# A change to a kernel

A Trainium2 kernel in raw Bass. Each change is traced through the code before it is run; then its result is given, and at the end why.

## The inputs

From the reference program:

~~~python
D_MODEL = 1024
BATCH = 1
SEQ = 256
DEPTH = 1
PLE_DIM = 256
SGU_CHUNK = 128
SGU_GROUPS = 8
SGU_WIDTH = D_MODEL
SGU_GROUP_DIM = SGU_WIDTH // SGU_GROUPS
ATT_HEADS = 16
HEAD_DIM = 64
ATT_WIDTH = ATT_HEADS * HEAD_DIM
MOBA_BLOCK = 256
MOBA_TOPK = 3
Q_CHUNK = 64
REL_BUCKETS = 32
REL_MAX_DIST = 1024
D_FF = 4 * D_MODEL
EPS = 1e-6
SPLITS = (SGU_WIDTH, SGU_WIDTH, ATT_WIDTH, ATT_WIDTH, ATT_WIDTH, D_MODEL, D_MODEL)
IN_COLS = sum(SPLITS)
_gather_blocks = jax.vmap(jax.vmap(lambda blocks, idx: blocks[idx]))
SSD_HEAD_DIM = 64
D_SSD = D_MODEL
SSD_HEADS = D_SSD // SSD_HEAD_DIM
SSD_GROUPS = 2
SSD_STATE = 128
CONV_K = 4
SSD_CHUNK = 128
CONV_CH = D_SSD + 2 * SSD_GROUPS * SSD_STATE
ATTN_HEAD_DIM = 64
D_ATTN = D_MODEL
ATTN_Q_HEADS = D_ATTN // ATTN_HEAD_DIM
ATTN_KV_HEADS = 2
Q_PER_KV = ATTN_Q_HEADS // ATTN_KV_HEADS
D_KV = ATTN_KV_HEADS * ATTN_HEAD_DIM
WINDOW = 128
ATTN_SCALE = ATTN_HEAD_DIM ** -0.5
D_MIX = D_SSD + D_ATTN
MOE_GROUPS = 8
TOP_K = 2
def setup_inputs(seed=0):
    out = dict(first_inputs(seed))
    for name, value in second_inputs(seed + 1).items():
        if name != "x":
            out[name + "_2"] = value
    return out
def setup_inputs(seed=0):
    import zlib
    import numpy as np
    out = dict(_drawn_inputs(seed))
    spreads = {}
    factors = {'ln_v_g': 3.988,
     'ln_v_b': 6.666,
     'norm_ple_g': 5.083,
     'conv_b_2': 2.727,
     'd_skip_2': 6.491,
     'ssd_norm_2': 3.778,
     'attn_sinks_2': 5.111,
     'attn_norm_2': 2.793,
     'norm_ffn_2': 4.178,
     'norm_final_2': 2.818}
    for name, (base, spread) in spreads.items():
        noise = np.random.default_rng([zlib.crc32(name.encode()), seed]).standard_normal(out[name].shape)
        drawn = base * np.exp(spread * noise) if base else spread * noise
        out[name] = __import__('jax').numpy.asarray(drawn.astype(out[name].dtype))
    for name, factor in factors.items():
        out[name] = (out[name] * factor).astype(out[name].dtype)
    return out
~~~

## The kernel

This version passes the check below. Parts that the changes do not touch are left out, as marked.

~~~python
from contextlib import ExitStack
import math
import numpy as np
import concourse.bass as bass
from concourse import mybir
F32 = mybir.dt.float32
F32R = mybir.dt.float32r
I32 = mybir.dt.int32
ALU = mybir.AluOpType
ACT = mybir.ActivationFunctionType
AX_X = mybir.AxisListType.X
P = 128
D = 1024
S = 256
MT = S // P
KT = D // P
# ... lines 17 to 25 left out
NE, EG = 64, 8
# ... lines 27 to 34 left out
Q_SCALE = DH ** -0.5
# ... lines 36 to 59 left out
def program(nc, x_in, p_in, norm_mix_g, w_in, w_sgu, b_sgu, ln_v_g, ln_v_b, rel_bias, w_out, norm_ffn_g,
# ... lines 61 to 81 left out
    with ExitStack() as ctx:
        def sb(name, shape, dt=F32):
            return ctx.enter_context(nc.sbuf_tensor(name, shape, dt))
        def sem(name):
            return ctx.enter_context(nc.semaphore(name))
# ... lines 87 to 96 left out
        h_hi, heT, pick_r, pick_g, put, gates_seen, hT = in_turn(
            [("h_hi", [P, KT, S], F32R)],
            [("heT", [P, 4, P], F32), ("pick", [P, MT, 4, SLOTS], F32R), ("pick_g", [P, MT, 4, SLOTS], F32),
             ("put", [P, MT, P], F32R), ("gates_seen", [P, S], F32)],
            [("hT", [P, KT, S], F32)])
        hid_hi, hid_lo, t_hi, t_lo, xeT, _, h_e, y_lo, y_hi, areas = in_turn(
            [("hid_hi", [P, FT, S], F32R), ("hid_lo", [P, FT, S], F32R)],
            [("t_hi", [P, MT, D], F32R), ("t_lo", [P, MT, D], F32R), ("xeT", [P, KT, 2, P], F32),
             ("routing", [P, 2048 + 512], F32), ("h_e", [P, FE], F32), ("y_lo", [P, D], F32R), ("y_hi", [P, D], F32R)],
            [("areas", [P, 10, 2048], F32)])
        x = sb("x", [P, MT, D])
        soft = sb("soft", [P, 2, 384])
        softT = sb("softT", [P, 2, 384])
        cols = sb("cols", [P, NROWS + KT])
        ident = sb("ident", [P, P])
        upper = sb("upper", [P, P])
        above = sb("above", [P, P])
        ones = sb("ones", [P, P])
        one = sb("one", [P, 2])
        ffn_scale, mix_scale = sb("ffn_scale", [P, MT]), sb("mix_scale", [P, MT])
        window = sb("window", [P, S])
        table = sb("table", [BUCKETS + 1, HEADS])
        stats = sb("stats", [P, 16])
        peak = sb("peak", [P, 4, 2])
        head_sum = sb("head_sum", [P, 4, 4])
# ... lines 122 to 127 stand in the diff
        iota = sb("iota", [P, SLOTS])
        count_i = sb("count_i", [P, NE + 1], I32)
        iota_i = count_i[:, 0:SLOTS]
        def area(n, k=1):
            return areas[:, n:n + k, :].rearrange("p a n -> p (a n)")
        def rows_area(n):
            return area(n).rearrange("p (m c) -> p m c", m=MT)
        def cols_area(n, tiles=KT):
            return area(n, tiles * S // 2048).rearrange("p (k t) -> p k t", k=tiles)
        xn = rows_area(9)
        v_rows, u_rows, qT, kT, va, sga, sgb, yb = (rows_area(0), rows_area(1), cols_area(2), cols_area(3),
                                                   rows_area(4), rows_area(5), rows_area(6), rows_area(9))
        bias = area(7, 2).rearrange("p (h j) -> p h j", h=HEADS)
        w_s = area(7)[:, 0:1024].rearrange("p (g s) -> p g s", g=GROUPS)
        w_sT = area(7)[:, 1024:2048].rearrange("p (g s) -> p g s", g=GROUPS)
        small_rows, final_rows = area(5)[0:NROWS, 0:P], area(5)[0:KT, P:2 * P]
        ln_vecs = rows_area(4)
        hid = area(9)
        final_g = area(8)[:, 0:D]
        xg = rows_area(7)
        p_rows = area(8)[:, 1024:1536].rearrange("p (m c) -> p m c", m=MT)
        pT_hi, pT_lo = hid_hi[:, 0:2, :], hid_lo[:, 0:2, :]
        p_proj = rows_area(9)
        gate_rows = rows_area(5)
        q2T, xraw, xc, sz = (cols_area(0), area(1, 2)[:, 0:CT * (S + TAPS - 1)].rearrange("p (c t) -> p c t", c=CT),
                             area(3, 2)[:, 0:CT * S].rearrange("p (c t) -> p c t", c=CT), rows_area(5))
        scale_row = area(6)[:, 0:S]
        xtok, xdt, y, att = rows_area(6), rows_area(7), rows_area(8), rows_area(9)
        k2T = area(4)[:, 1024:1536].rearrange("p (g t) -> p g t", g=2)
        v2 = area(4)[:, 1536:1792].rearrange("p (m c) -> p m c", m=MT)
        b_tok = area(4)[:, 1792:2048].rearrange("p (g n) -> p g n", g=2)
        dt_cols = area(3)[0:HEADS, 0:S]
        decay = area(1).rearrange("p (h l) -> p h l", h=HEADS)
        state = area(2)[:, 0:1024]
# ... lines 162 to 170 stand in the diff
        logits = area(3)[:, 0:144].rearrange("p (m e) -> p m e", m=MT)
        one_hot = area(3)[:, 1100:1100 + 768].rearrange("p (n m e) -> p n m e", n=6, m=MT)
        marks, above_b, ones_b = (area(3)[:, 1100 + 128 * n:1100 + 128 * n + 64].bitcast(mybir.dt.bfloat16) for n in range(3))
        marks = marks.rearrange("p (m e) -> p m e", m=MT)
        def routing(at, *dims):
# ... lines 176 to 178 left out
            return area(3)[:, at:at + n].rearrange(spec, m=MT, **dict(zip(letters, dims)))
        tops, below, firsts, chosen = routing(144, 9), routing(162, 9, EG), routing(306, 9), routing(324, 9, EG)
        rest, tops2, below2, firsts2, chosen2 = (routing(468, 9, EG), routing(612, 9), routing(630, 9, EG), routing(774, 9),
# ... lines 182 to 187 stand in the diff
                                                                sem("bucket_loaded"), sem("heads_loaded"))
        dtw_loaded, router_loaded, line_stored, bias_loaded = (sem("dtw_loaded"), sem("router_loaded"),
                                                               sem("line_stored"), sem("bias_loaded"))
        gains_loaded, out_stored = sem("gains_loaded"), sem("out_stored")
# ... lines 192 to 208 left out
        merged, x_ready, hid_squared, hid_rounded, hid_ready = (sem("merged"), sem("x_ready"), sem("hid_squared"),
# ... lines 210 to 216 left out
        sums_made, sums_ready, cb_made, cb_ready = sem("sums_made"), sem("sums_ready"), sem("cb_made"), sem("cb_ready")
        end_exp, seg_made, seg_ready, decay_exp, decay_ready = sem("end_exp"), sem("seg_made"), sem("seg_ready"), sem("decay_exp"), sem("decay_ready")
# ... lines 219 to 226 stand in the diff
        gated, upped, silu_ready, he_ready = sem("gated"), sem("upped"), sem("silu_ready"), sem("he_ready")
        he_turned, heT_ready, put_turned, put_ready = sem("he_turned"), sem("heT_ready"), sem("put_turned"), sem("put_ready")
# ... lines 229 to 232 left out
        out_ready = sem("out_ready")
# ... lines 234 to 237 left out
            def link(ins):
                count[0] += 1
                ins.then_inc(step, 1)
                eng.wait_ge(step, count[0])
# ... lines 242 to 263 left out
        TURNS = [(xn, "norm_mix_g"), (yb, None), (x, "norm_ffn_g"), (x, "norm_ple_g"),
                 (x, "norm_mix_2"), (att, "attn_norm"), (y, "ssd_norm"), (x, "norm_ffn_2")]
        T_MIX, T_MERGED, T_FFN, T_PLE, T_MIX2, T_ATT, T_SSD, T_FFN2 = range(8)
        X_MLP, X_PLE, X_OUT1, X_MIX2, X_MOE = 4, 8, 10, 14, 18
# ... lines 268 to 276 left out
        def _(sp):
            sp.dma_start(x[:, :, :], x_in[0].rearrange("(m p) c -> p m c", p=P)).then_inc(x_loaded, 16)
            def load_rows():
# ... lines 280 to 283 left out
                for name, (first, n) in ROWS.items():
# ... lines 285 to 293 left out
                    sp.dma_start(small_rows[first:first + n], src).then_inc(rows_loaded, 16)
            for q in range(2 * NP):
# ... lines 296 to 303 left out
                if q == 1:
                    sp.dma_start(table[0:BUCKETS, :], rel_bias).then_inc(table_loaded, 16)
                    sp.dma_start(area(6)[0:BUCKETS + 1, 0:LINE], bucket_of_line).then_inc(bucket_loaded, 16)
                    sp.dma_start(w_s, w_sgu[0].rearrange("g t s -> t g s")).then_inc(ws_loaded, 16)
                if q == 3:
                    sp.dma_start(ln_vecs[:, 0, :], ln_v_g.to_broadcast([P, D])).then_inc(ln_loaded, 16)
                    sp.dma_start(ln_vecs[:, 1, :], ln_v_b.to_broadcast([P, D])).then_inc(ln_loaded, 16)
                if q == 11:
                    for n, v in enumerate((dt_bias, a_log, d_skip, attn_sinks)):
                        sp.dma_start(heads4[:, n, :], v.to_broadcast([P, HEADS])).then_inc(heads_loaded, 16)
# ... lines 314 to 343 left out
            sp.wait_ge(marks_done, 1)
# ... lines 345 to 352 left out
            for m in range(MT):
                sp.wait_ge(out_ready, m + 1)
                sp.dma_start(out[0, P * m:P * m + P, :], xn[:, m, :]).then_inc(out_stored, 16)
            sp.wait_ge(out_stored, 16 * MT)
        @block.gpsimd
        def _(pool):
# ... lines 359 to 384 left out
            pool.dma_start(final_g, norm_final_g.rearrange("(a n) -> a n", a=1).to_broadcast([P, D])).then_inc(final_loaded, 16)
            pool.dma_start(p_rows, p_in[0, 0].rearrange("(m p) c -> p m c", p=P)).then_inc(p_loaded, 16)
            for half in range(2):
                at = slice(512 * half, 512 * half + 512)
                pool.wait_ge(x_ready, X_MLP + 2 * half + 2)
                if half == 0:
                    pool.wait_ge(final_loaded, 16)
                nc.gpsimd.tensor_tensor(xg[:, :, at], x[:, :, at], final_g[:, at].unsqueeze(1).to_broadcast([P, MT, 512]),
# ... lines 393 to 395 left out
            for m in range(MT):
                nc.gpsimd.tensor_scalar(x[:, m, :], xg[:, m, :], stats[:, 8 + m:9 + m], 1.0, ALU.mult, ALU.mult).then_inc(x_ready, 1)
            nc.gpsimd.memset(xraw[:, :, 0:TAPS - 1], 0.0).then_inc(pads_zero, 1)
            pool.wait_ge(row_ready, 1)
            for j in range(3):
                pool.wait_ge(emptied_a, emptied("a", AT["xbc", j]))
# ... lines 402 to 425 stand in the diff
            act_ = nc.scalar.activation
            def sum_squares(src, n, squared, first=0):
                for i in range(D // n):
                    part = slice(n * i, n * i + n)
                    last = act_(squared[:, 0, part], src[:, 0, part], ACT.Square,
                                accum_out=stats[:, first + i:first + i + 1])
# ... lines 432 to 435 left out
            def norm(t, n_stats):
                norms[0] += 1
                act.wait_ge(mean_ready, norms[0])
                act_(stats[:, 4:4 + n_stats], stats[:, 4:4 + n_stats], ACT.Sqrt).then_inc(root_ready, 1)
# ... lines 440 to 445 left out
            def turn(t, places=range(4)):
                _, gain = TURNS[t]
# ... lines 448 to 463 left out
            def empty(kind, j):
                p = AT[kind, j]
                act.wait_ge(panel_done, p + 1)
                for b, engine in enumerate(EMPTIED_BY[kind]):
                    if engine != "a":
                        continue
                    bank = banks[pair_of(p) + b]
# ... lines 471 to 479 left out
                    elif kind in ("q", "k", "q2"):
                        dst = {"q": qT, "k": kT, "q2": q2T}[kind][:, 4 * j + 2 * b:4 * j + 2 * b + 2, :]
                        ins = act_(dst.rearrange("p k t -> p (k t)"), bank[:, :], ACT.Copy,
                                   scale=1.0 if kind == "k" else Q_SCALE)
# ... lines 484 to 497 left out
            def hidden(j):
                for b in range(2):
                    act.wait_ge(hid_squared, 2 * j + b + 1)
                    at = 1024 * (j % 2) + 512 * b
                    act_(hid_hi[:, 4 * j + 2 * b:4 * j + 2 * b + 2, :].rearrange("p k t -> p (k t)"), hid[:, at:at + 512],
                         ACT.Copy).then_inc(hid_rounded, 1)
# ... lines 504 to 511 left out
            def head_turned(n):
# ... lines 513 to 515 left out
                act_(softT[:, n % 2, :], banks[6 + n % 2][:, 0:384], ACT.Copy).then_inc(softT_ready, 1)
            act.wait_ge(consts_made, 1)
            norm_x(x_loaded, 16, xn)
            act_(xn[:, 1, :], x[:, 1, :], ACT.Copy, scale=stats[:, 9:10]).then_inc(xn_a, 1)
# ... lines 520 to 528 left out
            act_(stats[:, 14:16], stats[:, 14:16], ACT.Sqrt).then_inc(v_root, 1)
# ... lines 530 to 558 left out
            act_(pT_hi.rearrange("p k t -> p (k t)"), banks[0][:, :], ACT.Copy).then_inc(pT_rounded, 1)
# ... lines 560 to 562 left out
            for half in range(2):
                for m in range(MT):
                    act_(p_proj[:, m, 512 * half:512 * half + 512], banks[2 * half + m][:, :], ACT.Copy).then_inc(p_kept, 1)
# ... lines 566 to 574 left out
            act_(dtw_hi[:, :, :], dtw[:, :, :], ACT.Copy).then_inc(dtw_rounded, 1)
# ... lines 576 to 584 left out
            act.wait_ge(x_ready, X_PLE)
# ... lines 586 to 590 left out
            act_(stats[:, 4:8], stats[:, 4:8], ACT.Sqrt).then_inc(root_ready, 2)
# ... lines 592 to 598 left out
            act_(dts[:, 2], dts[:, 1], ACT.Exp, scale=-1.0).then_inc(dt_exp, 1)
# ... lines 600 to 622 left out
            for b in (1, 3):
                act.wait_ge(x_turned, b + 1)
                act_(xtok[:, b // 2, 512:1024], banks[b][:, :], ACT.Copy).then_inc(xtok_a, 1)
# ... lines 626 to 635 left out
            act_(state[:, 0:512], banks[0][:, :], ACT.Copy)
            act_(state[:, 512:1024], banks[1][:, :], ACT.Copy).then_inc(state_ready, 1)
# ... lines 638 to 645 left out
            for half in range(2):
                turn(T_FFN2, (2 * half + 1,))
                for m in range(MT):
                    part = slice(512 * half, 512 * half + 512)
                    last = act_(rows_area(2)[:, m, part], x[:, m, part], ACT.Square,
                                accum_out=stats[:, 2 * half + m:2 * half + m + 1])
            last.then_inc(squares, 1)
# ... lines 653 to 667 stand in the diff
                act_(h_e[:, :], banks[2][:, :], ACT.Silu).then_inc(silu_ready, 1)
                if odd and not last:
                    gather(couple + 1, 0)
                act.wait_ge(he_turned, i + 1)
                act_(heT[:, :, :].rearrange("p c s -> p (c s)"), banks[2][:, :], ACT.Copy).then_inc(heT_ready, 1)
                act.wait_ge(put_turned, i + 1)
                if not first:
                    act.wait_ge(ye_d, i)
                act_(gates_seen[:, :], banks[3][:, 0:S], ACT.Copy, accum_out=gate_of_slot).then_inc(gate_kept, 1)
                if odd and not last:
                    gather(couple + 1, 1)
                act.wait_ge(gate_kept, i + 1)
                act.wait_ge(downed, i + 1)
                for half in range(2):
                    act_(y_hi[:, 512 * half:512 * half + 512], banks[half][:, :], ACT.Copy, scale=gate_of_slot).then_inc(ye_a, 1)
            gather(0, 0)
            gather(0, 1, 2)
            experts(0, 0, first=True)
            experts(0, 1)
            act.wait_ge(marks_done, 1)
# ... lines 688 to 703 left out
            act.wait_ge(x_ready, X_MOE)
# ... lines 705 to 707 left out
        def _(pe):
# ... lines 709 to 723 left out
            def product(psum, a, a_at, b, b_at, start, stop, shared=False):
                for n, (i, j) in enumerate(((0, 0), (0, 1), (1, 0))):
                    last = mm(psum, a[i][a_at], b[j][b_at], start=(start and n == 0), stop=(stop and n == 2),
                              skip_group_check=shared)
# ... lines 728 to 769 left out
            def scores(n, q, k, k_tile):
# ... lines 771 to 774 left out
                bank = banks[4 + n % 2]
                mm(bank[:, 0:S], q[r, head // 2, P:S], k[r, k_tile, :], start=True, stop=True)
                mm(bank[:, S:S + P], q[r, head // 2, 0:P], k[r, k_tile, 0:P], start=True, stop=True).then_inc(scored, 1)
# ... lines 778 to 784 left out
            def values(n, v, c0):
                pe.wait_ge(softT_ready, n + 1)
                bank, b = banks[6 + n % 2], n % 2
                mm(bank[:, 384:448], softT[:, b, 256:384], v[:, 0, c0:c0 + DH], start=True, stop=True)
                mm(bank[:, 448:512], softT[:, b, 0:128], v[:, 0, c0:c0 + DH], start=True, stop=False)
                mm(bank[:, 448:512], softT[:, b, 128:256], v[:, 1, c0:c0 + DH], start=False, stop=True).then_inc(heads_out, 1)
# ... lines 791 to 793 left out
            turn_tile(banks[4][:, NROWS:NROWS + KT], final_rows, ident[0:KT, 0:KT]).then_inc(rows_turned, 1)
# ... lines 795 to 851 left out
            for j in range(8):
# ... lines 853 to 870 left out
                for k in range(KT):
                    if k % 4 == 0:
                        pe.wait_ge(w_ready, 2 * p + k // 4 + 1)
                    if j == 7 and k == 4:
                        pe.wait_ge(p_kept, 4)
                        pe.wait_ge(x_ready, 2)
# ... lines 877 to 884 left out
            pe.wait_ge(x_ready, X_MLP)
# ... lines 886 to 892 left out
            pe.wait_ge(x_ready, X_MLP + 2)
# ... lines 894 to 898 left out
            pe.wait_ge(x_ready, X_PLE)
# ... lines 900 to 1023 left out
            pe.wait_ge(x_ready, X_OUT1 + 2)
# ... lines 1025 to 1027 left out
            def route(half):
                pe.wait_ge(hT_d, 4 * T_FFN2 + half + 1)
                pe.wait_ge(hT_a, 4 * T_FFN2 + half + 1)
                for m in range(MT):
                    for k in range(4 * half, 4 * half + 4):
                        last = mm(banks[m][:, 0:72], hT[:, k, P * m:P * m + P], routerw[:, k, :], start=(k == 0), stop=(k == KT - 1))
                return last
            route(0)
            pe.wait_ge(x_ready, X_MIX2)
            turn(T_FFN2, (2, 3))
            route(1).then_inc(routed, 1)
# ... lines 1039 to 1041 left out
            pe.wait_ge(marks_ready, 1)
            pe.wait_ge(flags_made, 2)
            ranks = banks[3]
            mm(ranks[:, 0:NE], above_b, marks[:, 0, :], start=True, stop=True)
            mm(ranks[:, NE:2 * NE], ones_b, marks[:, 0, :], start=True, stop=False)
# ... lines 1047 to 1061 stand in the diff
                        for y in (y_hi, y_lo):
                            last = mm(banks[4 + 2 * m + half][:, :], put[:, m, :], y[:, 512 * half:512 * half + 512],
                                      start=False, stop=False)
                last.then_inc(scattered, 1)
            def experts(couple, odd, first_one=False, last_one=False):
                i = 2 * couple + odd
                pe.wait_ge(xe_a, 2 * couple + 2)
                pe.wait_ge(xe_d, 2 * couple + 2)
                for w, bank, done in (("gate", banks[2], gated), ("up", banks[3], upped)):
                    if w == "up" and not first_one:
                        pe.wait_ge(put_ready, i)
                    for e in range(2):
                        if w == "gate":
                            pe.wait_ge(pair_landed["odd_gate" if odd else w, e], 16 * (couple + 1))
                        else:
                            pe.wait_ge(pair_landed[w, e], 16 * (i + 1))
                    for k in range(KT):
                        for e in range(2):
                            last = mm(bank[SLOTS * e:SLOTS * e + SLOTS, :], xeT[:, k, odd, SLOTS * e:SLOTS * e + SLOTS],
                                      expert_panel(w, e, odd)[:, k, :], start=(k == 0), stop=(k == KT - 1))
# ... lines 1082 to 1085 left out
                if odd and not last_one:
                    pe.wait_ge(picked, couple + 2)
# ... lines 1088 to 1094 left out
                pe.wait_ge(picked_g, couple + 1)
# ... lines 1096 to 1099 left out
                if odd and not last_one:
                    pe.wait_ge(xe_a, 2 * couple + 3)
                    pe.wait_ge(xe_d, 2 * couple + 3)
                    gather(couple + 1, 1)
# ... lines 1104 to 1106 left out
                if odd and not last_one:
                    pe.wait_ge(xe_a, 2 * couple + 4)
                    pe.wait_ge(xe_d, 2 * couple + 4)
# ... lines 1110 to 1114 left out
                            last = mm(banks[half][SLOTS * e:SLOTS * e + SLOTS, :], heT[:, c, SLOTS * e:SLOTS * e + SLOTS],
                                      expert_panel("down", e, odd)[:, c, 512 * half:512 * half + 512],
                                      start=(c == 0), stop=(c == 3))
# ... lines 1118 to 1126 stand in the diff
                with pe.Fori(1, PAIRS // 2 - 1) as j:
                    experts(first + j, 0)
                    experts(first + j, 1)
                final = first + (PAIRS // 2 - 1)
                experts(final, 0)
                experts(final, 1, last_one=True)
                pe.wait_ge(put_ready, 2 * final + 2)
# ... lines 1134 to 1141 stand in the diff
            rest_of_pass(0)
            with pe.If(fullest > SLOTS):
                with pe.Fori(1, PASSES) as r:
# ... lines 1145 to 1150 left out
        def _(dve):
            link = linker(dve, dve_step)
            tt, ts, stt = nc.vector.tensor_tensor, nc.vector.tensor_scalar, nc.vector.scalar_tensor_tensor
            copy, recip = nc.vector.tensor_copy, nc.vector.reciprocal
            norms = [0]
            def sum_squares(src, n, squared, first=1):
                for i in range(D // n):
                    part = slice(n * i, n * i + n)
                    last = nc.vector.tensor_tensor_reduce(squared[:, 1, part], src[:, 1, part], src[:, 1, part], 1.0, 0.0,
                                                          ALU.mult, ALU.add, stats[:, first + i:first + i + 1])
                link(last)
            def rstd(n_stats, width, in_halves=False):
                norms[0] += 1
                dve.wait_ge(squares, norms[0])
                if in_halves:
                    link(tt(stats[:, 0:n_stats], stats[:, 0:n_stats], stats[:, n_stats:2 * n_stats], ALU.add))
                ts(stats[:, 4:4 + n_stats], stats[:, 0:n_stats], 1.0 / width, EPS, ALU.mult, ALU.add).then_inc(mean_ready, 1)
                dve.wait_ge(root_ready, norms[0])
                recip(stats[:, 8:8 + n_stats], stats[:, 4:4 + n_stats]).then_inc(rstd_ready, 1)
                dve.wait_ge(rstd_ready, norms[0])
            def turn(t, places=range(4)):
                _, gain = TURNS[t]
# ... lines 1173 to 1194 left out
            def hidden(j, next_split):
# ... lines 1196 to 1200 left out
                for b in range(2):
# ... lines 1202 to 1205 left out
                    tt(rest, part, rounded, ALU.subtract).then_inc(hid_ready, 1)
            def empty(kind, j):
                p = AT[kind, j]
                dve.wait_ge(panel_done, p + 1)
                for b, engine in enumerate(EMPTIED_BY[kind]):
                    if engine != "d":
                        continue
                    bank = banks[pair_of(p) + b]
# ... lines 1214 to 1229 left out
            def head_scores(n):
                b, h, bank = n % 2, n % HEADS, banks[4 + n % 2]
# ... lines 1232 to 1236 left out
                if n < HEADS:
                    tt(soft[:, b, 0:S], bank[:, 0:S], mask, ALU.add)
                    tt(soft[:, b, S:384], bank[:, S:384], own, ALU.add).then_inc(scores_taken, 1)
                else:
                    stt(soft[:, b, 0:S], bank[:, 0:S], mix_scale[:, 1:2], mask, ALU.mult, ALU.add)
                    stt(soft[:, b, S:384], bank[:, S:384], mix_scale[:, 0:1], own, ALU.mult, ALU.add).then_inc(scores_taken, 1)
# ... lines 1243 to 1249 left out
            def head_output(n, dst):
# ... lines 1251 to 1256 left out
                bank = banks[6 + b]
                ts(dst[:, 0, DH * h:DH * h + DH], bank[:, 384:448], head_sum[:, n % 4, 3:4], None, ALU.mult)
                ts(dst[:, 1, DH * h:DH * h + DH], bank[:, 448:512], head_sum[:, n % 4, 2:3], None, ALU.mult).then_inc(heads_kept, 1)
# ... lines 1260 to 1263 left out
            ts(xn[:, 0, :], x[:, 0, :], stats[:, 8:9], None, ALU.mult).then_inc(xn_d, 1)
            dve.wait_ge(rows_turned, 1)
            copy(cols[:, :], banks[4][:, 0:NROWS + KT]).then_inc(cols_ready, 1)
            dve.wait_ge(cols_ready, 1)
            both_gains = cols[:, ROWS["norm_mix_2"][0]:ROWS["norm_mix_2"][0] + KT]
            tt(both_gains, both_gains, cols[:, NROWS:NROWS + KT], ALU.mult).then_inc(mix_gain, 1)
# ... lines 1270 to 1274 left out
            copy(soft[0:HEADS, :, :].rearrange("p a b -> p (a b)")[:, 0:LINE], banks[5][0:HEADS, :]).then_inc(line_copied, 1)
            dve.wait_ge(ws_turned, 1)
            copy(w_sT[:, 0:4, :].rearrange("p g t -> p (g t)"), banks[6][:, :])
            copy(w_sT[:, 4:8, :].rearrange("p g t -> p (g t)"), banks[7][:, :]).then_inc(wsT_ready, 1)
# ... lines 1279 to 1287 left out
            ts(stats[:, 14:16], stats[:, 14:16], 1.0 / D, EPS, ALU.mult, ALU.add).then_inc(v_mean, 1)
# ... lines 1289 to 1357 left out
            def add_mlp(half):
                dve.wait_ge(panel_done, AT["ff2", 6 + half] + 1)
                for m in range(MT):
                    part = x[:, m, 512 * half:512 * half + 512]
                    stt(part, banks[4 + 2 * m + half][:, :], ffn_scale[:, m:m + 1], part, ALU.mult, ALU.add).then_inc(x_ready, 1)
# ... lines 1363 to 1369 left out
            dve.wait_ge(x_ready, X_MLP)
# ... lines 1371 to 1374 left out
            tt(dtw_lo[:, :, :], dtw[:, :, :], dtw_hi[:, :, :], ALU.subtract).then_inc(dtw_ready, 1)
            def add_ple(half):
# ... lines 1377 to 1379 left out
                for m in range(MT):
                    dve.wait_ge(emptied_a, emptied("a", AT["pg", half]) - 1 + m)
                    link(tt(gate_rows[:, m, at], gate_rows[:, m, at], p_proj[:, m, at], ALU.mult))
                    tt(x[:, m, at], x[:, m, at], gate_rows[:, m, at], ALU.add).then_inc(x_ready, 1)
# ... lines 1384 to 1390 left out
            dve.wait_ge(x_ready, X_PLE)
# ... lines 1392 to 1400 left out
            ts(stats[:, 6:8], stats[:, 6:8], 1.0 / D, EPS, ALU.mult, ALU.add).then_inc(mean_ready, 2)
# ... lines 1402 to 1407 left out
            copy(scale_row, banks[5][:, 0:S]).then_inc(row_ready, 1)
# ... lines 1409 to 1419 left out
            stt(dts[:, 1], dts[:, 0], -1.0, dts[:, 0], ALU.mult, ALU.max).then_inc(dt_in, 1)
            ts(neg_sink[:, :], heads4[:, 3, :], -1.0, None, ALU.mult).then_inc(sink_ready, 1)
            dve.wait_ge(sink_ready, 1)
            dve.wait_ge(dt_exp, 1)
            ts(dts[:, 3], dts[:, 2], 1.0, None, ALU.add).then_inc(dt_in, 1)
# ... lines 1425 to 1468 left out
            for b in (0, 2):
                dve.wait_ge(x_turned, b + 1)
                copy(xtok[:, b // 2, 0:512], banks[b][:, :]).then_inc(xtok_d, 1)
# ... lines 1472 to 1484 left out
            tt(dts[:, 7, 0], dts[:, 14, 0], dts[:, 6, 0], ALU.subtract).then_inc(sums_ready, 1)
            dve.wait_ge(cb_made, 1)
            tt(cbm.rearrange("p m g l -> p (m g) l"), banks[1][:, :].rearrange("p (n l) -> p n l", n=4),
               upper[:, :].unsqueeze(1).to_broadcast([P, 4, P]), ALU.mult).then_inc(cb_ready, 1)
# ... lines 1489 to 1502 left out
            def decays(n):
# ... lines 1504 to 1506 left out
                tt(part, part, cbm[:, m, q // 2:q // 2 + 1, :].to_broadcast([P, 4, P]), ALU.mult).then_inc(decay_ready, 1)
# ... lines 1508 to 1543 left out
            dve.wait_ge(x_ready, X_OUT1)
            for half in range(2):
                dve.wait_ge(panel_done, NP - 1 + half)
                for m in range(MT):
                    part = x[:, m, 512 * half:512 * half + 512]
                    tt(part, banks[4 + 2 * m + half][:, :], part, ALU.add).then_inc(x_ready, 1)
# ... lines 1550 to 1552 left out
            dve.wait_ge(routed, 1)
            for m in range(MT):
                last = ts(logits[:, m, :], banks[m][:, 0:72], stats[:, 8 + m:9 + m], None, ALU.mult)
# ... lines 1556 to 1559 left out
            row = lambda v: v.rearrange("p m g -> p (m g)")
            every = [P, MT * 9, EG]
            order = iota[:, 0:EG].unsqueeze(1).to_broadcast(every)
            def first_of(values, top, under, first, one):
                link(nc.vector.tensor_reduce(row(top), rows(values), AX_X, ALU.max))
                link(tt(rows(under), rows(values), row(top).unsqueeze(2).to_broadcast(every), ALU.is_lt))
                link(stt(rows(under), rows(under), 1000.0, order, ALU.mult, ALU.add))
                link(nc.vector.tensor_reduce(row(first), rows(under), AX_X, ALU.min))
                link(tt(rows(one), order, row(first).unsqueeze(2).to_broadcast(every), ALU.is_equal))
            first_of(scores, tops, below, firsts, chosen)
            group_one, best, second = chosen[:, :, 0, :], chosen[:, :, experts_only, :], chosen2[:, :, experts_only, :]
            link(stt(rows(rest), rows(chosen), -3e38, rows(scores), ALU.mult, ALU.add))
            first_of(rest, tops2, below2, firsts2, chosen2)
            in_group = group_one.unsqueeze(3).to_broadcast([P, MT, EG, EG])
            both = rest[:, :, experts_only, :]
            link(tt(rows(rest), rows(chosen), rows(chosen2), ALU.add))
            tt(marks.rearrange("p m (g e) -> p m g e", g=EG), both, in_group, ALU.mult).then_inc(marks_ready, 1)
            tt(steps, tops2[:, :, experts_only], tops[:, :, experts_only], ALU.subtract)
            tt(from_top, scores[:, :, 0, :], tops[:, :, 0:1].to_broadcast([P, MT, EG]), ALU.subtract).then_inc(route_max, 1)
            place = one_hot[:, 4]
            dve.wait_ge(marks_ready, 1)
# ... lines 1581 to 1590 stand in the diff
                link(recip(gate_one, gate_sum))
                link(ts(gate_two, step_exp, 1.0, None, ALU.add))
                link(recip(gate_two, gate_two))
                link(tt(gate_two, gate_two, gate_one.to_broadcast([P, MT, EG]), ALU.mult))
                link(tt(step_exp, step_exp, gate_two, ALU.mult))
                by = lambda v: v.unsqueeze(3).to_broadcast([P, MT, EG, EG])
                of_best, of_second = below[:, :, experts_only, :], below2[:, :, experts_only, :]
                link(tt(of_best, best, by(gate_two), ALU.mult))
                link(tt(of_second, second, by(step_exp), ALU.mult))
                link(tt(rows(below), rows(below), rows(below2), ALU.add))
                link(tt(one_hot[:, 3].rearrange("p m (g e) -> p m g e", g=EG), of_best, in_group, ALU.mult))
            slots4 = iota[:, :].unsqueeze(1).unsqueeze(1).to_broadcast([P, MT, 4, SLOTS])
            def choose(couple, at_pair, first=False):
                if not first:
                    dve.wait_ge(gathered, 4 * couple)
                    dve.wait_ge(picked_g, couple)
                at = bass.ds(at_pair * 4, 4)
                tt(pick_r[:, :, :, :], slots4, place[:, :, at].unsqueeze(3).to_broadcast([P, MT, 4, SLOTS]), ALU.is_equal).then_inc(picked, 1)
            def choose_gates(couple, at_pair):
                at = bass.ds(at_pair * 4, 4)
                dve.wait_ge(picked, couple + 1)
# ... lines 1612 to 1618 stand in the diff
                    choose(couple + 1, at_pair + 1)
                dve.wait_ge(silu_ready, i + 1)
                dve.wait_ge(upped, i + 1)
                tt(h_e[:, :], banks[3][:, :], h_e[:, :], ALU.mult).then_inc(he_ready, 1)
                if odd and not last:
                    gather(couple + 1, 0)
                    gather(couple + 1, 1)
                    dve.wait_ge(put_turned, i + 1)
                    choose_gates(couple + 1, at_pair + 1)
                dve.wait_ge(gate_kept, i + 1)
                if not first:
                    dve.wait_ge(scattered, i)
                ts(put[:, :, :].rearrange("p m t -> p (m t)"), banks[3][:, 0:S], 0.0, None, ALU.is_gt).then_inc(put_ready, 1)
                dve.wait_ge(downed, i + 1)
                for half in range(2):
                    dve.wait_ge(ye_a, 2 * i + half + 1)
                    last_part = stt(y_lo[:, 512 * half:512 * half + 512], banks[half][:, :], gate_of_slot,
# ... lines 1636 to 1644 stand in the diff
            fullest = dve.value_load(count_i[0:1, NE:NE + 1], min_val=0, max_val=S)
            with dve.Fori(1, PAIRS // 2 - 1) as j:
                experts(j, j, 0)
# ... lines 1648 to 1650 left out
            with dve.If(fullest > SLOTS):
                for r in range(1, PASSES):
                    couples = PAIRS // 2
                    ts(place, place, -float(SLOTS), None, ALU.add).then_inc(moved, 1)
                    dve.wait_ge(moved, r)
                    choose(r * couples, 0)
                    gather(r * couples, 0)
                    gather(r * couples, 1, 3)
# ... lines 1659 to 1665 left out
            for b in range(4):
                part = x[:, b // 2, 512 * (b % 2):512 * (b % 2) + 512]
                tt(part, banks[4 + b][:, :], part, ALU.add).then_inc(x_ready, 1)
            dve.wait_ge(x_ready, X_MOE)
# ... lines 1670 to 1676 stand in the diff
        'attn_norm_2', 'w_out_2', 'norm_ffn_2', 'w_router_group_2', 'w_router_expert_2', 'w_gate_2', 'w_up_2',
        'w_down_2', 'norm_final_2']
# ... lines 1679 to 1701 left out
~~~

## The check

Each version is built for the chip and then run in the instruction-level simulator with its race detector on. The run must end, and the outputs must be finite and agree with the reference within bounds. A version can fail by a data race, a semaphore race, a deadlock, NaN or inf, wrong values, a read of memory that it has not written, or a refusal by the build. The simulator fills memory that was never written with NaN and refuses most reads of bytes that still belong to an earlier tile.

## Change 1, to the kernel above

~~~diff
--- before.py
+++ after.py
@@ -122,6 +122,7 @@
         sink_e = sb("sink_e", [P, 4, 2])
         heads4 = sb("heads4", [P, 4, HEADS])
         neg_sink = sb("neg_sink", [P, HEADS])
+        moe_gain = sb("moe_gain", [P, KT])
         dtw_hi, dtw_lo = sb("dtw_hi", [P, KT, HEADS], F32R), sb("dtw_lo", [P, KT, HEADS], F32R)
         dts_all = sb("dts_all", [P, 16 * MT * HEADS])
         dtw = dts_all[:, 0:KT * HEADS].rearrange("p (k h) -> p k h", k=KT)
@@ -162,9 +163,8 @@
         xde = area(2)[:, 1024:2048]
         cbm = sb("cbm_all", [P, 512])[:, :].rearrange("p (m g l) -> p m g l", m=MT, g=2)
         dts = dts_all[:, :].rearrange("p (n m h) -> p n m h", n=16, m=MT)
-        t_all = rows_area(1)
         zeros = area(4)[:, 0:256].bitcast(mybir.dt.bfloat16)
-        gains = rows_area(5)
+        final_gain = area(5)[:, 0:D]
         routerw = area(4)[:, 512:512 + KT * (EG + NE)].rearrange("p (k n) -> p k n", k=KT)
         pick = pick_r[:, :, :, :].bitcast(F32)
         gate_of_slot = stats[:, 0:1]
@@ -182,6 +182,10 @@
                                                  routing(792, 9, EG))
         steps, from_top, step_exp, group_exp = routing(936, EG), routing(952, EG), routing(968, EG), routing(984, EG)
         gate_sum, gate_one, gate_two = routing(1000, 1), routing(1002, 1), routing(1004, EG)
+        def by_row(t):
+            return t.rearrange("t (k p) -> t k p", k=KT)
+        def by_column(row):
+            return row.rearrange("t (p k) -> t k p", k=KT)
         banks = [ctx.enter_context(nc.psum_tensor(f"bank{b}", [P, 512], F32)) for b in range(8)]
         x_loaded, p_loaded, rows_loaded, ws_loaded = sem("x_loaded"), sem("p_loaded"), sem("rows_loaded"), sem("ws_loaded")
         ln_loaded, table_loaded, bucket_loaded, heads_loaded = (sem("ln_loaded"), sem("table_loaded"),
@@ -219,8 +223,8 @@
         diag_made, diag_taken, xde_ready, state_made, state_ready, off_made = (sem("diag_made"), sem("diag_taken"), sem("xde_ready"),
                                                                                sem("state_made"), sem("state_ready"), sem("off_made"))
         y_gated, att_ready, wo2_done = sem("y_gated"), sem("att_ready"), sem("wo2_done")
-        t_made, t_rounded, t_ready, routed, route_max, route_exp, marks_ready, ranks_made, marks_done = (
-            sem("t_made"), sem("t_rounded"), sem("t_ready"), sem("routed"), sem("route_max"), sem("route_exp"), sem("marks_ready"), sem("ranks_made"), sem("marks_done"))
+        t_rounded, t_ready, routed, route_max, route_exp, marks_ready, ranks_made, marks_done = (
+            sem("t_rounded"), sem("t_ready"), sem("routed"), sem("route_max"), sem("route_exp"), sem("marks_ready"), sem("ranks_made"), sem("marks_done"))
         pair_landed = {(w, e): sem(f"{w}{e}_landed") for w in ("gate", "odd_gate", "up", "down")
                        for e in range(2)}
         picked, gathered, xe_a, xe_d = sem("picked"), sem("gathered"), sem("xe_by_scalar"), sem("xe_by_vector")
@@ -402,24 +406,13 @@
                 part = xraw[:, 4 * j:4 * j + 2, TAPS - 1:]
                 nc.gpsimd.tensor_tensor(part, part, scale_row.unsqueeze(1).to_broadcast([P, 2, S]), ALU.mult).then_inc(xbc_scaled, 1)
             pool.wait_ge(y_gated, 1)
-            pool.dma_start(gains[:, 0, :], norm_ffn_2.to_broadcast([P, D])).then_inc(gains_loaded, 16)
-            pool.dma_start(gains[:, 1, :], norm_final.rearrange("(a n) -> a n", a=1).to_broadcast([P, D])).then_inc(gains_loaded, 16)
+            pool.dma_start(moe_gain[:, :], norm_ffn_2[0].rearrange("(p k) -> p k", k=KT)).then_inc(gains_loaded, 16)
+            pool.dma_start(final_gain, norm_final.rearrange("(a n) -> a n", a=1).to_broadcast([P, D])).then_inc(gains_loaded, 16)
             pool.dma_start(routerw[:, :, 0:EG], columns(w_router_group, 0, EG)).then_inc(router_loaded, 16)
             pool.dma_start(routerw[:, :, EG:], columns(w_router_expert, 0, NE)).then_inc(router_loaded, 16)
             nc.gpsimd.memset(area(4)[:, 0:256], 0.0).then_inc(zeros_made, 1)
             nc.gpsimd.tensor_copy(above_b, above[:, :]).then_inc(flags_made, 1)
             nc.gpsimd.tensor_copy(ones_b, ones[:, :]).then_inc(flags_made, 1)
-            pool.wait_ge(gains_loaded, 32)
-            for half in range(2):
-                pool.wait_ge(x_ready, X_OUT1 + 2 * half + 2)
-                for m in range(MT):
-                    to, row, gain = (v.rearrange(order, k=KT)[:, :, 64 * half:64 * half + 64]
-                                     for v, order in ((t_all[:, m, :], "t (k p) -> t k p"), (x[:, m, :], "t (p k) -> t k p"),
-                                                      (gains[:, 0, :], "t (p k) -> t k p")))
-                    nc.gpsimd.tensor_tensor(to, row, gain, ALU.mult).then_inc(t_made, 1)
-            for m in range(MT):
-                pool.wait_ge(t_rounded, m + 1)
-                nc.gpsimd.tensor_tensor(t_lo[:, m, :], t_all[:, m, :], t_hi[:, m, :].bitcast(F32), ALU.subtract).then_inc(t_ready, 1)
         @block.scalar
         def _(act):
             link = linker(act, act_step)
@@ -653,15 +646,17 @@
             norm(T_FFN2, MT)
             act.wait_ge(rstd_ready, norms[0])
             for m in range(MT):
-                act.wait_ge(t_made, 3 + m)
-                link(act_(t_all[:, m, :], t_all[:, m, :], ACT.Copy, scale=stats[:, 8 + m:9 + m]))
-                act_(t_hi[:, m, :], t_all[:, m, :], ACT.Copy).then_inc(t_rounded, 1)
+                act_(by_row(t_hi[:, m, :]), by_column(x[:, m, :]), ACT.Copy, scale=stats[:, 8 + m:9 + m]).then_inc(t_rounded, 1)
+            act.wait_ge(gains_loaded, 32)
             act.wait_ge(route_max, 1)
             act_(step_exp, steps, ACT.Exp)
             act_(group_exp, from_top, ACT.Exp).then_inc(route_exp, 1)
             def gather(couple, half, bank=0):
                 act.wait_ge(gathered, 4 * couple + 2 * half + 1)
-                act_(xeT[:, 4 * half:4 * half + 2].rearrange("p k o s -> p (k o s)"), banks[bank][:, :], ACT.Copy).then_inc(xe_a, 1)
+                for k in (4 * half, 4 * half + 1):
+                    last = act_(xeT[:, k].rearrange("p o s -> p (o s)"), banks[bank][:, S * (k % 2):S * (k % 2) + S], ACT.Copy,
+                                scale=moe_gain[:, k:k + 1])
+                last.then_inc(xe_a, 1)
             def experts(couple, odd, first=False, last=False):
                 i = 2 * couple + odd
                 act.wait_ge(gated, i + 1)
@@ -1047,15 +1042,19 @@
             mm(ranks[:, NE:2 * NE], above_b, marks[:, 1, :], start=False, stop=True)
             mm(ranks[:, 2 * NE:3 * NE], ones_b, marks[:, 0, :], start=True, stop=False)
             mm(ranks[:, 2 * NE:3 * NE], ones_b, marks[:, 1, :], start=False, stop=True).then_inc(ranks_made, 1)
-            def gather(couple, half, first_bank=0):
+            def gathering(half, first_bank, parts_of_t):
                 for b in range(2):
                     for k in range(4 * half + 2 * b, 4 * half + 2 * b + 2):
-                        for m in range(MT):
-                            for t in (t_hi, t_lo):
+                        for t in parts_of_t:
+                            for m in range(MT):
                                 last = mm(banks[first_bank + b][:, S * (k % 2):S * (k % 2) + S], t[:, m, P * k:P * k + P],
                                           pick_r[:, m, :, :].rearrange("p e s -> p (e s)"),
-                                          start=(m == 0 and t is t_hi), stop=(m == 1 and t is t_lo))
-                    last.then_inc(gathered, 1)
+                                          start=(m == 0 and t is t_hi and k % 2 == 0), stop=(m == 1 and t is t_lo and k % 2 == 1),
+                                          skip_group_check=True)
+                    if t_lo in parts_of_t:
+                        last.then_inc(gathered, 1)
+            def gather(couple, half):
+                gathering(half, 0, (t_hi, t_lo))
             def scatter(i):
                 for m in range(MT):
                     for half in range(2):
@@ -1118,9 +1117,13 @@
                 last.then_inc(downed, 1)
             def start_pass(first):
                 pe.wait_ge(picked, first + 1)
-                gather(first, 0)
+                pe.wait_ge(t_rounded, MT)
+                gathering(0, 0, (t_hi,))
                 pe.wait_ge(marks_done, 1)
-                gather(first, 1, 2)
+                gathering(1, 2, (t_hi,))
+                pe.wait_ge(t_ready, MT)
+                gathering(0, 0, (t_lo,))
+                gathering(1, 2, (t_lo,))
                 experts(first, 0, first_one=True)
                 experts(first, 1)
             def rest_of_pass(first):
@@ -1134,8 +1137,6 @@
                 pe.wait_ge(ye_a, 4 * final + 4)
                 pe.wait_ge(ye_d, 2 * final + 2)
                 scatter(2 * final + 1)
-            pe.wait_ge(t_rounded, MT)
-            pe.wait_ge(t_ready, MT)
             start_pass(0)
             pe.wait_ge(marks_done, 1)
             fullest = pe.value_load(count_i[0:1, NE:NE + 1], min_val=0, max_val=S)
@@ -1581,10 +1582,16 @@
             dve.wait_ge(ranks_made, 1)
             ranks = banks[3]
             link(stt(place, ranks[:, 0:2 * NE].rearrange("p (m e) -> p m e", m=MT), 1.0, marks, ALU.add, ALU.mult))
-            def finish_routing():
+            def count_tokens():
                 link(nc.vector.tensor_reduce(gate_sum[:, 0, :], ranks[:, 2 * NE:3 * NE], AX_X, ALU.max))
                 copy(count_i[:, 0:NE], ranks[:, 2 * NE:3 * NE])
                 copy(count_i[:, NE:NE + 1], gate_sum[:, 0, :]).then_inc(marks_done, 1)
+            def rest_of_t():
+                for m in range(MT):
+                    dve.wait_ge(t_rounded, m + 1)
+                    stt(by_row(t_lo[:, m, :]), by_column(x[:, m, :]), stats[:, 8 + m:9 + m], by_row(t_hi[:, m, :].bitcast(F32)),
+                        ALU.mult, ALU.subtract).then_inc(t_ready, 1)
+            def finish_routing():
                 dve.wait_ge(marks_done, 1)
                 dve.wait_ge(route_exp, 1)
                 link(nc.vector.tensor_reduce(gate_sum[:, :, 0], group_exp, AX_X, ALU.add))
@@ -1612,7 +1619,10 @@
                 tt(pick_g[:, :, :, :], pick, one_hot[:, 3][:, :, at].unsqueeze(3).to_broadcast([P, MT, 4, SLOTS]), ALU.mult).then_inc(picked_g, 1)
             def gather(couple, half, bank=1):
                 dve.wait_ge(gathered, 4 * couple + 2 * half + 2)
-                copy(xeT[:, 4 * half + 2:4 * half + 4].rearrange("p k o s -> p (k o s)"), banks[bank][:, :]).then_inc(xe_d, 1)
+                for k in (4 * half + 2, 4 * half + 3):
+                    last = ts(xeT[:, k].rearrange("p o s -> p (o s)"), banks[bank][:, S * (k % 2):S * (k % 2) + S],
+                              moe_gain[:, k:k + 1], None, ALU.mult)
+                last.then_inc(xe_d, 1)
             def experts(couple, at_pair, odd, first=False, last=False):
                 i = 2 * couple + odd
                 if not odd and not last:
@@ -1636,9 +1646,12 @@
                                     y_hi[:, 512 * half:512 * half + 512].bitcast(F32), ALU.mult, ALU.subtract)
                 last_part.then_inc(ye_d, 1)
             choose(0, 0, True)
-            finish_routing()
+            count_tokens()
+            rest_of_t()
+            dve.wait_ge(gains_loaded, 32)
             gather(0, 0)
             gather(0, 1, 3)
+            finish_routing()
             choose_gates(0, 0)
             experts(0, 0, 0, first=True)
             experts(0, 0, 1)
@@ -1670,7 +1683,7 @@
             sum_squares(x, D, xn)
             rstd(MT, D)
             for m in range(MT):
-                stt(xn[:, m, :], x[:, m, :], stats[:, 8 + m:9 + m], gains[:, 1, :], ALU.mult, ALU.mult).then_inc(out_ready, 1)
+                stt(xn[:, m, :], x[:, m, :], stats[:, 8 + m:9 + m], final_gain, ALU.mult, ALU.mult).then_inc(out_ready, 1)
 _INS = ['x', 'p', 'norm_mix_g', 'w_in', 'w_sgu_spatial', 'b_sgu_spatial', 'ln_v_g', 'ln_v_b', 'rel_bias', 'w_out',
         'norm_ffn_g', 'w_ff1', 'w_ff2', 'norm_ple_g', 'w_ple_gate', 'w_ple_proj', 'norm_final_g', 'norm_mix_2',
         'w_in_2', 'conv_w_2', 'conv_b_2', 'dt_bias_2', 'a_log_2', 'd_skip_2', 'ssd_norm_2', 'attn_sinks_2',
~~~

### Trace

1. The hunks in order.
 - Adds `moe_gain` [P, 8], 32 bytes per partition.
 - Drops `t_all` (area 1). Replaces `gains = rows_area(5)` by `final_gain = area(5)[:, 0:D]`.
 - Adds `by_row`, `by_column`. Drops semaphore `t_made`.
 - Pool: the two gain DMAs get new targets; the t products and t_lo subtraction are removed.
 - ACT: writes t_hi straight from x, waits `gains_loaded`, and its `gather` scales by `moe_gain`.
 - PE: `gathering` has new start/stop flags and a hi/lo split; `start_pass` is reordered; two waits move inside it.
 - DVE: `finish_routing` is split into `count_tokens` and the remainder, and `rest_of_t` is new; `gather` scales by `moe_gain`.
 - DVE start order changes. The final `stt` reads `final_gain`.

2. Is the gain applied to the right element? `by_column` gives x[t, p*8+k] at (k, p), and `by_row` stores it at column 128k+p. The matmul takes `t[:, m, P*k:P*k+P]` as the stationary operand, so output partition p of tile k is feature 8p+k. `moe_gain` is loaded by "(p k) -> p k", so `moe_gain[p,k]` = g[8p+k]. The two agree. The gain per feature commutes with picking tokens. Each of ACT's k in (0,1) or (4,5) and DVE's (2,3) or (6,7) uses bank columns 256*(k%2), width 256, into `xeT[:, k]` of 2*128. Shapes close. A [P,1] SBUF scale with PSUM input is legal on both engines.

3. Do the new flags keep the sums? Bank 0, half 0, `(t_hi,)`: k=0 m=0 has start and clears the bank's bits; k=0 m=1 adds; k=1 m=0 has no start, and its columns' bits are clear, so it overwrites; k=1 m=1 adds. Bank 1 begins at k=2, even, so it also starts. The later `(t_lo,)` trip has no start anywhere and adds to all 512 columns. The Trainium skill's PSUM page gives this as one of the working idioms: `first_mm` only on the first matmul in the bank, with disjoint columns. For `(t_hi, t_lo)` together, k=1 comes after k=0 is complete, and again only k even starts. In `start_pass`, half 1 uses k=4..7 in banks 2 and 3, the same pattern. Stop falls on k odd, m=1, t_lo. Closed.

4. Could the split hit a bank still being read? `ranks` is bank 3. `gathering(1, 2, (t_hi,))` stands behind `pe.wait_ge(marks_done, 1)`, and `count_tokens` increments that on its last copy out of `ranks`. The `place` stt before it is linked. Banks 0 and 1 held logits, read by DVE before `choose` increments `picked`. Closed. `gathered` counts 1, 2 for banks 0, 1 and 3, 4 for banks 2, 3, on the lo trips only, matching ACT's 1 and 3 and DVE's 2 and 4.

5. Does anything wait in a circle? ACT: `norm`, t_hi for m=0,1 (`t_rounded` 2), `gains_loaded` 32, `route_max`, exps, then gather waiting for `gathered` 1. DVE has issued `route_max` before ranks; then `choose`, `count_tokens` (`marks_done`), `rest_of_t` on `t_rounded` 1 and 2, `gains_loaded`, then `gathered` 2. PE: `picked` 1, `t_rounded` 2, hi; `marks_done`; hi; `t_ready` 2; lo. PE's lo needs only DVE's `rest_of_t`, which needs only ACT. `finish_routing` then waits `route_exp`, which ACT issues before its gathers. Pool's DMAs need only `y_gated`. No cycle.

6. Is the new writer of t_lo ordered? t_lo is written by DVE after `t_rounded`, and ACT's t_hi comes after the norm over all of x, hence after output projection. Its inputs are x, `stats[:, 8+m]` (rstd waited in `norm` and in DVE's `rstd`), and t_hi behind `t_rounded`. t_lo = x*rstd − t_hi, the same split as before without the gain. PE waits `t_ready` 2. `moe_gain` is read by ACT and DVE after their own `gains_loaded` 32, the full count of both DMAs. Closed.

7. Who else owns the bytes of `final_gain`? `in_turn` receives three lists, whose body is left out. The printed lists and areas can still be matched. Third list: `areas`, 10 × 2048 words. Second list, in words: t_hi 0–2048, t_lo 2048–4096, xeT 4096–6144, routing 6144–8704, h_e, y_lo, y_hi. The routing entry is never used by name (`_`) and its place is area 3 plus 512 words of area 4; logits and one_hot are at area(3) and zeros at area(4)[0:256]. That fits lists laid end to end from a shared base. The old `t_all = rows_area(1)` under t_lo fits too.

8. Continue the sum. h_e is [P, FE]; it receives `banks[2][:, :]`, 512 columns, so FE = 512: words 8704–9216. y_lo: 9216–10240. y_hi: 10240–11264. Area 5 begins at 5*2048 = 10240. So y_hi is `area(5)[:, 0:1024]` exactly.

9. Before the change, `gains[:, 0, :]` was that range, and its last reader was Pool's product; the final gain sat at `gains[:, 1, :]`, area 5 words 1024–2048, past y_hi. Now `final_gain = area(5)[:, 0:D]` is on y_hi itself. Does anything rewrite it after the experts? The DMA is issued once, after `y_gated`. ACT's `act_(y_hi[:, 512 * half:512 * half + 512], banks[half][:, :], ACT.Copy, scale=gate_of_slot)` writes both halves, all 1024 words, at i=0, at i=1, and through the last expert pair. The printed end of DVE only runs the x additions, `sum_squares`, `rstd` and the stt reading `final_gain`. No printed line reloads it.

10. Would that overlap show as a race? The DMA completes before ACT passes `gains_loaded` 32, which precedes any y_hi write. DVE's last read follows `ye_a` waits and the final x additions. Thus every pair is ordered. The bytes are written, finite gated expert outputs in place of the norm gain, so neither NaN nor an unwritten read follows.

11. Remaining places. Space grows by 32 bytes. `norm_ffn_2[0]` replaces a [1, D] broadcast source and yields the D vector. `fullest` still follows `marks_done` on PE. The lines of the overflow pass are left out; `start_pass` there would meet already satisfied t waits.

12. Weighing: ordering, flags and layout close. The final gain lies under y_hi by the words of the printed lists, and every schedule overwrites it before the output multiplication. The forecast is finite but wrong outputs; the only reservation is that `in_turn`'s body is not printed.

Verdict before the run: it gives wrong values (chance of passing: 6 in 100).

### Result

The version read memory that it had not written, or went out of bounds.

~~~text
RuntimeError: Attempt to read data for sbuf tensor areas (id: 26) accessed memory that's potentially conflicting with
  - y_hi (line 92, 
~~~

## Trying a fix

Steps 8 and 9 found this: `final_gain` covers words 10240–11264 of `areas`, exactly `y_hi`. The cut message names both, which fits the final `stt`; the simulator refuses the bytes outright. The upper half of area 5, its earlier place, frees it.

~~~diff
--- before.py
+++ after.py
@@ -165,5 +165,5 @@
         dts = dts_all[:, :].rearrange("p (n m h) -> p n m h", n=16, m=MT)
         zeros = area(4)[:, 0:256].bitcast(mybir.dt.bfloat16)
-        final_gain = area(5)[:, 0:D]
+        final_gain = area(5)[:, D:2 * D]
         routerw = area(4)[:, 512:512 + KT * (EG + NE)].rearrange("p (k n) -> p k n", k=KT)
         pick = pick_r[:, :, :, :].bitcast(F32)
~~~

The gain now occupies words 11264–12288, past the end of `y_hi`, where `gains[:, 1, :]` survived until the output before the change. No size, semaphore count or order changes, and `moe_gain` has its own tensor. The refusal seems to come at the last multiplication, so most of the kernel had run. What remains is a value fault or a race reported only after the end; the split, the flags and the waits were closed in the trace. Chance of passing: 93 in 100.

The patched version passed the check.

The pass confirms that moving `final_gain` off `y_hi`'s bytes cures the fault, with no added wait and nothing of change 1 given up; the patched version was not run on a chip. The exact words still rest on the unprinted body of `in_turn`, so the run bears out the move and not each figure. The other new operand, `moe_gain`, is a tensor of its own, and no other printed place needs mending.

## Why change 1 failed

The rule comes from the check: the simulator refuses most reads of bytes that belong to another tile, even where they hold finite data and every access is ordered. Before the change, the late read used `gains[:, 1, :]`, past `y_hi`, and the only printed reader of the shared half, `gains[:, 0, :]`, was Pool's product, ahead of the experts.

On a chip (not run) the code settles the harm: nothing printed reloads the gain, so the output would be multiplied by expert results.

The trace in hindsight. Steps 7 to 9 reached the cause with the right arithmetic. Step 10 went wrong: "neither NaN nor an unwritten read follows". It tested whether the bytes had been written and whether the accesses were ordered, and assumed that finite bytes would flow on to the comparison. It did not test the other half of the check, which stands printed: the simulator "refuses most reads of bytes that still belong to an earlier tile". `y_hi` and `areas` are separate tensors in separate `in_turn` lists. ACT's writes made the range `y_hi`'s, and no printed line rewrites it through `areas`, so the read was refused before any output was compared. Step 12's forecast of wrong values follows from that slip.

Two details elsewhere are misplaced, though their conclusions stand. Step 4 says that `marks_done` is raised on the last copy out of `ranks`; it is raised on the copy from `gate_sum`, which DVE issues after that one. Step 6 places ACT's wait on `rstd_ready` in `norm`; the printed wait is the line after the call. The patched version passed with the new flags, the split and the waits of steps 3 to 6 unchanged.

To carry over. When an edit moves a long-lived operand within overlaid buffers, add up which tensors of the other lists share its new bytes and whether any is written between its load and its last read. If one is, this simulator refuses most such reads rather than reporting wrong values.
